# A change to a kernel

A Trainium2 kernel in raw Bass. Each change is traced through the code before it is run; then its result is given, and at the end why.

## The inputs

From the reference program:

~~~python
D_MODEL = 1024
BATCH = 1
SEQ = 256
DEPTH = 1
DEC_BATCH = 8
DEC_SEQ = 8
PAST_LEN = 2048
PAGE_SIZE = 128
HEAD_DIM = 64
MIX_WIDTH = D_MODEL
CONV_CH = MIX_WIDTH // 4
CONV_K = 31
NSA_HEADS = MIX_WIDTH // 2 // HEAD_DIM
NSA_KV_HEADS = max(1, NSA_HEADS // 4)
GQA_GROUP = NSA_HEADS // NSA_KV_HEADS
CMP_BLOCK = 64
SEL_BLOCK = 64
N_SEL = 16
WINDOW = 512
Q_BLOCK = 64
FORCE_SCORE = 1e4
RET_HEADS = MIX_WIDTH // 4 // HEAD_DIM
RET_CHUNK = 128
N_EXPERTS = 32
TOP_K = 4
D_FF = D_MODEL
SWIGLU_LIMIT = 7.0
SWIGLU_ALPHA = 1.702
MOE_BLOCK = 128
PLE_DIM = 256
DEEPNORM_ALPHA = (2 * DEPTH) ** 0.25
DEEPNORM_BETA = (8 * DEPTH) ** -0.25
LN_EPS = 1e-5
NEG_INF = -1e30
TINY = 1e-30
COL_CONV = 2 * CONV_CH
COL_Q = NSA_HEADS * HEAD_DIM
COL_KV = 6 * NSA_KV_HEADS * HEAD_DIM
COL_GATE = 3 * NSA_HEADS
COL_RET = 4 * RET_HEADS * HEAD_DIM
IN_COLS = COL_CONV + COL_Q + COL_KV + COL_GATE + COL_RET
kernel_name = 'hybrid_conv_nsa_retention_moe_decoder_step'
~~~

The reference program's inputs, by name, type and shape:

~~~text
x_prompt: float32 [1, 256, 1024]
x_sample: float32 [8, 8, 1024]
p_prompt: float32 [1, 1, 256, 256]
p_sample: float32 [1, 8, 8, 256]
cache_nsa_kv: float32 [1, 160, 128, 4, 2, 64]
cache_win_kv: float32 [1, 8, 512, 2, 2, 64]
state_ret: float32 [1, 8, 4, 64, 64]
state_conv: float32 [1, 8, 30, 256]
page_table: int32 [8, 16]
w_in: float32 [1, 1024, 2840]
w_out: float32 [1, 1024, 1024]
conv_w: float32 [1, 31, 256]
conv_b: float32 [1, 256]
conv_ln_g: float32 [1, 256]
conv_ln_b: float32 [1, 256]
ret_norm_g: float32 [1, 256]
ln1_g: float32 [1, 1024]
ln1_b: float32 [1, 1024]
w_router: float32 [1, 1024, 32]
b_router: float32 [1, 32]
w_up: float32 [1, 32, 1024, 2048]
b_up: float32 [1, 32, 2048]
w_down: float32 [1, 32, 1024, 1024]
b_down: float32 [1, 32, 1024]
w_ple: float32 [1, 256, 1024]
w_plg: float32 [1, 1024, 1024]
ln2_g: float32 [1, 1024]
ln2_b: float32 [1, 1024]
~~~

## The kernel

This version passes the check below. Parts that the changes do not touch are left out, as marked.

~~~python
import math
F = 4
D, NPR, NB, TS = 1024, 256, 8, 8
NSM = NB * TS
NT = NPR + NSM
KT = D // 128
HD, HEADS, KV, GQ = 64, 8, 2, 4
PAST, PAGE = 2048, 128
NPG = PAST // PAGE
WIN = 512
RH, CC, CK = 4, 256, 31
NE, TOPK, FF, PLE = 32, 4, 1024, 256
CAP = 128
ROUNDS = -(-NT // CAP)
ENTRY = 16
# ... lines 16 to 19 left out
MT = [128, 128, 64]
TQ, TCK, TSK, TWK, TRQ, TRK, TA, TG, TCV, TSV, TWV, TGATE, TRV, TRG = 0, 4, 5, 6, 7, 9, 11, 13, 15, 16, 17, 18, 19, 21
NTILE = 23
def const_layout():
# ... lines 24 to 28 left out
    for group in (sizes, late):
        at = 0
# ... lines 31 to 52 left out
    put("iota", np.tile(np.arange(128.0), (128, 1)))
# ... lines 54 to 124 left out
def build(nc, A, O):
# ... lines 126 to 128 left out
    f32, f32r, i32, u32 = mybir.dt.float32, mybir.dt.float32r, mybir.dt.int32, mybir.dt.uint32
    ALU, ACT, AX = mybir.AluOpType, mybir.ActivationFunctionType, mybir.AxisListType.X
    MUL, ADD, SUB, MAXOP = ALU.mult, ALU.add, ALU.subtract, ALU.max
    JOB = jobs()
    LAY, NCONST, NLATE, LATE = const_layout()
    TE, VE, SE, GE = nc.tensor, nc.vector, nc.scalar, nc.gpsimd
    ctx = ExitStack()
    with ctx:
        def sem(name):
            return ctx.enter_context(nc.semaphore(name))
        def many(name, n):
            return [sem(f"{name}{k}") for k in range(n)]
        SLOT = 2048
        YCOLS = 2 * D + 3 * 128
        SIZE = 52960 - 8 * SLOT - YCOLS
        with nc.sbuf_tensor("early", [128, 8 * SLOT], f32) as early_part, nc.sbuf_tensor("early_rows", [128, YCOLS], f32) as early_rows:
# ... lines 145 to 149 left out
        arena = ctx.enter_context(nc.sbuf_tensor("arena", [128, SIZE], f32))
        page_ids = ctx.enter_context(nc.sbuf_tensor("page_ids", [1, NB * NPG], i32))
        items_i = ctx.enter_context(nc.sbuf_tensor("items_i", [1, 1], i32))
# ... lines 153 to 156 left out
        y_dram = nc.dram_tensor("y_dram", [NT * TOPK, D], f32).ap()
        conv_w = ctx.enter_context(nc.sbuf_tensor("conv_w", [128, 2, CK + 1], f32))
        psum = ctx.enter_context(nc.psum_tensor("psum", [128, 8, 512], f32))
# ... lines 160 to 174 left out
        C0 = U0 + NTILE * NT
# ... lines 176 to 192 left out
        def const(name, *dims):
            o, n = LAY[name]
            return split((late_sb if name in LATE else early_sb)[:, o:o + n], dims or (n,))
        ident, ones = const("ident"), const("ones")
# ... lines 197 to 208 left out
        xc.at = X0 + 3072 + 4096
# ... lines 210 to 228 left out
        S, Qbd, Vnew = su.take(2688), su.take(NB, 64), su.take(128)
# ... lines 230 to 235 left out
        acc = Cut(U0, C0).take(3, D)
        h = Cut(U0 + 3 * D, C0).take(3, D)
        ln = Cut(R0, M0).take(2, D)
        ec = Cut(X0, SIZE)
        wr, br, hu, pT, xg = ec.take(KT, NE), ec.take(NE), ec.take(2 * FF), ec.take(2, NT), ec.take(D)
        gg, uu = ec.take(8, CAP), ec.take(8, CAP)
        bup = ec.take(NE, 16)
        NI = ROUNDS * NE
        Mk, G = ec.take(3, NE), ec.take(3, 3, NE)
        lg, top8, idxf, neg_top = ec.take(NE), ec.take(3, 8), ec.take(3, TOPK), ec.take(3)
        g4, gsum = ec.take(3, TOPK), ec.take(3)
        rank, past1, past2, flat = ec.take(3, TOPK), ec.take(3, TOPK), ec.take(3, TOPK), ec.take(3, TOPK)
        r1 = ec.take(8)
# ... lines 249 to 251 left out
        ln2 = split(hu, (2, D))
        choices = gg.rearrange("p a b -> p (a b)")
        onehot, weighted = (split(choices[:, n * 3 * TOPK * NE:(n + 1) * 3 * TOPK * NE], (3, TOPK, NE)) for n in range(2))
        act_sb = Cut(U0 + 6 * D, C0).take(8, CAP)
        slots = ec.take(NI, ENTRY).bitcast(i32)
        entries = ec.take(3, TOPK, ENTRY).bitcast(i32)
        chunk_in = [arena[:, k * SLOT:(k + 1) * SLOT] for k in range(4)] + [arena[:, R0:R0 + SLOT], arena[:, M0:M0 + SLOT]]
        assert SLOT <= KT * NT and SLOT == 2 * D
        many_i = page_ids
        bdn = hu[:, 0:D]
        sg = hu[:, D:2 * D]
# ... lines 263 to 270 stand in the diff
        const_in, late_in, x_in, ids_in = sem("const_in"), sem("late_in"), sem("x_in"), sem("ids_in")
        w_in_here, cmp_here, sel_here = many("w_in_here", 4), many("cmp_here", 2), many("sel_here", NB)
# ... lines 273 to 279 stand in the diff
        pgc_ready = sem("pgc_ready")
        s_max, s_exp, s_fac, s_scaled = sem("s_max"), sem("s_exp"), sem("s_fac"), sem("s_scaled")
        pmean_ready, pc_max, pc_exp, pc_ready = sem("pmean_ready"), sem("pc_max"), sem("pc_exp"), sem("pc_ready")
        p_max, p_exp, p_fac, p_scaled = sem("p_max"), sem("p_exp"), sem("p_fac"), sem("p_scaled")
        kd_ready, qd_ready, rets_ready = sem("kd_ready"), sem("qd_ready"), sem("rets_ready")
        ret_e, ret_done, convn_in, conv_sig, mix_ready = sem("ret_e"), sem("ret_done"), sem("convn_in"), sem("conv_sig"), sem("mix_ready")
        states_ready = sem("states_ready")
        h_ready, top_ready, top_exp, sig_e = sem("h_ready"), sem("top_ready"), sem("top_exp"), sem("sig_e")
        mask_ready, G_ready, items_ready, rank_ready = sem("mask_ready"), sem("G_ready"), sem("items_ready"), sem("rank_ready")
        w_here, hi_ready, lo_ready, chunk_used = many("w_here", 6), sem("hi_ready"), sem("lo_ready"), sem("chunk_used")
        act_hi_ready, act_lo_ready = sem("act_hi_ready"), sem("act_lo_ready")
        h_stored, slots_clear, entries_in, flat_ready = sem("h_stored"), sem("slots_clear"), sem("entries_in"), sem("flat_ready")
        slots_full, xg_clear, xg_here = sem("slots_full"), sem("xg_clear"), sem("xg_here")
# ... lines 293 to 299 stand in the diff
        y_ready, y_sent, y_here, y_out = sem("y_ready"), sem("y_sent"), many("y_here", 3 * TOPK), sem("y_out")
        rows_out, states_out, wincopy_out, conv_out = sem("rows_out"), sem("states_out"), sem("wincopy_out"), sem("conv_out")
        dve_step, act_step, pool_step, dve_loop, dve_tail = sem("dve_step"), sem("act_step"), sem("pool_step"), sem("dve_loop"), sem("dve_tail")
        def bank(job):
            return JOB[job] % 8
        def ps(job):
            return psum[:, bank(job), :]
# ... lines 307 to 313 left out
        def steps(eng, s, start=0):
            n = [0]
            def seen(ins):
                n[0] += 1
                ins.then_inc(s, 1)
                eng.wait_ge(s, start + n[0])
            seen.count = n
            return seen
        PER, SPLIT = 12, 11
# ... lines 323 to 325 left out
        def page_loader(eng):
            regs = [eng.alloc_register(f"page{n}") for n in range(4)]
            def page_loads(b, dst, part, here):
                with eng.Fori(0, NPG // 4) as k:
                    eng.load(regs, page_ids[0:1, bass.ds(k * 4 + b * NPG, 4)])
                    pages = [eng.snap(reg, min_val=0, max_val=A["pages"].shape[0] - 1) for reg in regs]
                    for n, page in enumerate(pages):
                        eng.dma_start(dst[:, bass.ds(k * 1024 + n * 256, 256)],
                                      A["pages"][bass.ds(page, 1), :, part * 256:part * 256 + 256].rearrange("a p n -> (a p) n"))\
                            .then_inc(here, 16)
# ... lines 336 to 338 left out
        def window_load(eng, b):
            eng.dma_start(win[:, b % 4], A["windows"][b]).then_inc(sel_here[b], 16)
        @block.sync
        def _(sp):
            sp.dma_start(page_ids[:, :], A["page_table"]).then_inc(ids_in, 16)
# ... lines 344 to 351 left out
            sp.dma_start(early_sb, A["early"]).then_inc(const_in, 16)
            sp.dma_start(slot_dram, A["empty"]).then_inc(slots_clear, 16)
# ... lines 354 to 366 left out
            sp.dma_start(w_plg, A["w_plg"]).then_inc(plg_in, 16)
            full(sp, ("o", 2))
            sp.dma_start(late_sb, A["late"]).then_inc(late_in, 16)
            sp.dma_start(s_in, A["state_ret"]).then_inc(sin_in, 16)
            sp.dma_start(w_ple, A["w_ple"]).then_inc(ple_in, 16)
# ... lines 372 to 378 stand in the diff
            sp.wait_ge(rows_out, 16 * 13)
            sp.wait_ge(conv_out, 48)
            full(sp, ("mx", 2))
            sp.dma_start(ln, A["ln"][:, 0:2]).then_inc(ln1_in, 16)
            sp.dma_start(wr, A["w_router"]).then_inc(moe_in, 16)
            sp.dma_start(br, A["b_router"]).then_inc(moe_in, 16)
            sp.dma_start(bup, A["b_up"]).then_inc(moe_in, 16)
# ... lines 386 to 391 stand in the diff
                if c < 8:
                    dst, src = chunk_in[buf], up[e, c] if isinstance(e, int) else up[bass.ds(e, 1), c].rearrange("e p n -> (e p) n")
                else:
                    dst = chunk_in[buf].rearrange("p (a n) -> p a n", a=2)
# ... lines 396 to 408 left out
            def next_weights(i, t, e, c, buf, last=False):
                if t == (3 if last else 11):
                    sp.wait_ge(chunk_used, i * PER + (8 + t + 1 + 3))
                else:
                    sp.wait_ge(lo_ready, i * SPLIT + (8 + t + 1))
# ... lines 414 to 429 left out
            n_items = sp.value_load(items_i[0:1, 0:1], min_val=NE, max_val=NI)
            def stream(r):
                first_loads(r)
                with sp.Fori(0, NE - 2) as e:
                    item_loads(r * NE + e, e)
                last_loads(r * NE + NE - 2)
            stream(0)
            for r in range(1, ROUNDS):
                with sp.If(n_items > r * NE):
                    for c in range(6):
                        i, t = (r * NE - 2, 10 + c) if c < 2 else (r * NE - 1, c - 2)
                        next_weights(i, t, 0, c, c, i == r * NE - 1)
# ... lines 442 to 451 stand in the diff
            def mm(out, lhsT, rhs, start, stop):
                return TE.matmul(out, lhsT, rhs, start=start, stop=stop, skip_group_check=True)
            def turn(out, in_):
                return TE.transpose(out, in_, ident[0:in_.shape[0], 0:in_.shape[0]])
            def close(ins, job):
                ins.then_inc(bank_full[bank(job)], 1)
# ... lines 458 to 503 left out
                close(mm(ps(job)[:, 0:32], const("headsum"), pcm, True, True), job)
# ... lines 505 to 533 left out
            for p in range(4):
# ... lines 535 to 551 left out
                pe.wait_ge(vnew_in, 32)
# ... lines 553 to 672 left out
            for z in range(2):
                job = ("ri", z)
                open_bank(pe, job)
                for hh in (z, z + 2):
                    for b in range(NB):
                        last = mm(ps(job)[0:64, hh * 64:hh * 64 + 64], q_wide[head(hh), hh // 2, b],
                                  s_in[head(hh), hh // 2, b], b == 0, b == NB - 1)
                close(last, job)
            for hp in range(2):
                job = ("rS_s", hp)
                open_bank(pe, job)
# ... lines 684 to 691 stand in the diff
                    open_bank(pe, job)
                    for k in range(2):
                        last = mm(ps(job)[0:MT[m], :], pT[:, k, tok(m)], w_ple[:, k, c * 512:c * 512 + 512], k == 0, k == 1)
# ... lines 695 to 772 left out
            for j in range(3):
                last = mm(ps(job)[:, 0:NE], ones[0:MT[j], :], Mk[0:MT[j], j], j == 0, j == 2)
# ... lines 775 to 778 left out
            open_bank(pe, job)
            pe.wait_ge(G_ready, 1)
            for m in range(3):
# ... lines 782 to 789 stand in the diff
                    open_bank(pe, job)
                    close(mm(ps(job)[0:MT[m], :], gate_parts[:, tok(m)], bias_parts[:, c * 512:c * 512 + 512], True, True), job)
            def turn_x(i):
                pe.wait_ge(xg_here, i * 16 + 16)
                for k in range(KT):
                    last = turn(psum[:, 6 + k // 4, (k % 4) * CAP:(k % 4 + 1) * CAP], xg[:, k * 128:k * 128 + 128])
                last.then_inc(x_turned, 1)
            def turn_hidden(i, many_slots, x_next, begin):
                pe.wait_ge(hu_ready, i * 4 + 4)
                pe.wait_ge(xlo_ready, x_next)
                with pe.If(many_slots > 0):
                    for s, to in ((0, 6), (1, 4)):
                        if s and not begin:
                            pe.wait_ge(y_ready, i)
                        for j in range(8):
                            last = turn(psum[:, to + j // 4, (j % 4) * CAP:(j % 4 + 1) * CAP], hu[:, 2 * j * 128 + s:2 * (j + 1) * 128:2])
                        last.then_inc(hu_turned, 1)
                with pe.If(many_slots < 1):
# ... lines 808 to 811 left out
                    last.then_inc(hu_turned, 2)
            def up_product(i, s, ready, many_slots):
                pe.wait_ge(xhi_ready, i + 1)
                pe.wait_ge(xlo_ready, i + 1)
                def product(passes):
                    for k in range(KT):
                        pe.wait_ge(hi_ready, ready + (k + 1))
                        for n_pass, (x, w) in enumerate(passes):
                            if w is w_lo:
                                pe.wait_ge(lo_ready, ready + (k + 1))
# ... lines 822 to 834 left out
            def down_product(i, first, many_slots):
                pe.wait_ge(act_hi_ready, i + 1)
                pe.wait_ge(act_lo_ready, i + 1)
# ... lines 838 to 840 left out
                def product(passes, rows):
                    for q in range(3):
                        at = (first + q) % 3
                        pe.wait_ge(hi_ready, ready + (q + 1))
                        for n_pass, (x, w) in enumerate(passes):
                            if w is w_lo:
                                pe.wait_ge(lo_ready, ready + (q + 1))
# ... lines 848 to 855 left out
                with pe.If(many_slots > 0):
                    product(((act_hi, w_hi), (act_lo, w_hi), (act_hi, w_lo)), CAP)
                with pe.If(many_slots < 1):
                    product(((act_hi, w_hi), (act_hi, w_lo)), HALF)
            def is_many(i):
                return pe.value_load(many_i[0:1, bass.ds(i, 1)], min_val=0, max_val=1)
            def item(i, begin, end):
                here = is_many(i)
                turn_hidden(i, here, i + 1 if end == NE else i + 2, begin)
                if end < NE:
                    up_product(i + 1, i * PER + 8, i * SPLIT + 8, is_many(i + 1))
                if end < NE - 1:
                    pe.wait_ge(turned_read, i * 2 + 2)
                    turn_x(i + 2)
# ... lines 870 to 878 stand in the diff
                item(i0, r == 0, 1)
                with pe.Fori(1, NE - 2) as e:
# ... lines 881 to 886 stand in the diff
            open_bank(pe, job)
            for n, k in enumerate((6, 7, 0, 1, 2, 3, 4, 5)):
                if n == 4:
# ... lines 890 to 892 left out
                for c in range(2):
                    last = mm(ps(job)[half[c], :], hT[:, k, tok(2)], w_plg[:, k, c * 512:c * 512 + 512], n == 0, n == KT - 1)
# ... lines 895 to 900 left out
            pe.wait_ge(items_ready, 1)
            n_items = pe.value_load(items_i[0:1, 0:1], min_val=NE, max_val=NI)
            stream(0)
# ... lines 904 to 909 stand in the diff
            def root(n, v):
                act.wait_ge(var_ready, n + 1)
                SE.activation(v, v, ACT.Sqrt).then_inc(std_ready, 1)
# ... lines 913 to 917 left out
            def tile_load(j):
                act.dma_start(w_in[:, j % 4], A["w_in"][j]).then_inc(w_in_here[j % 4], 16)
            act.dma_start(xT, A["xT"]).then_inc(x_in, 16)
            for j in range(4):
                tile_load(j)
            act.dma_start(convS[:, 0, :, 0:CK - 1], A["state_conv"][:, 0]).then_inc(conv_in, 16)
            act.dma_start(convS[:, 1, :, 0:CK - 1], A["state_conv"][:, 1]).then_inc(conv_in, 16)
            act.dma_start(conv_w[:, :, :], A["conv_w"]).then_inc(conv_in, 16)
            act.dma_start(vecs, A["vecs"]).then_inc(vec_in, 16)
            for j in range(NTILE):
                full(act, ("proj", j))
                scale = 0.125 if j in (TQ, TQ + 1, TQ + 2, TQ + 3, TRK, TRK + 1) else 1.0
                SE.activation(uT[:, j], ps(("proj", j))[:, 0:NT], ACT.Copy, scale=scale).then_inc(bank_free[bank(("proj", j))], 1)
# ... lines 931 to 946 left out
            act.dma_start(Vnew[0:64], kvR[0:64, 2, 5]).then_inc(vnew_in, 16)
            act.dma_start(Vnew[64:128], kvR[0:64, 2, 3]).then_inc(vnew_in, 16)
# ... lines 949 to 1031 left out
            SE.activation(bias_parts, bdn[0:3 * NE], ACT.Copy).then_inc(bias_hi, 1)
            for m in range(3):
                M = MT[m]
                act.wait_ge(top_ready, m + 1)
                SE.activation(g4[0:M, m], top8[0:M, m, 0:4], ACT.Exp, bias=neg_top[0:M, m:m + 1], accum_out=gsum[0:M, m:m + 1]).then_inc(top_exp, 1)
# ... lines 1037 to 1044 left out
            def rows_copy(i):
                act.wait_ge(x_turned, i + 1)
                SE.activation(x_hi.rearrange("p (a k) n -> p a (k n)", a=2), psum[:, 6:8, :], ACT.Copy).then_inc(xhi_ready, 1)
            def last_squash():
# ... lines 1049 to 1052 left out
                SE.activation(sg[0:64, 512:D], ps(job)[64:128], ACT.Sigmoid).then_inc(bank_free[bank(job)], 1)
# ... lines 1054 to 1057 left out
            def high(s, at, buf):
                act.wait_ge(w_here[buf], s // 6 * 16 + 16)
                act.wait_ge(chunk_used, s + 1)
                SE.activation(w_hi[:, at], chunk_in[buf], ACT.Copy).then_inc(hi_ready, 1)
            def hidden_copy(i, used):
                for n in range(4):
                    if n < 3:
                        act.wait_ge(up_done, i * 3 + (n + 1))
                    else:
                        act.wait_ge(chunk_used, used + 3)
                    SE.activation(hu[0:CAP, n * 512:n * 512 + 512], psum[0:CAP, n, :], ACT.Copy).then_inc(hu_ready, 1)
            def is_many(i):
                return act.value_load(many_i[0:1, bass.ds(i, 1)], min_val=0, max_val=1)
            def result_copy(i, used, many_slots):
                with act.If(many_slots > 0):
                    act.wait_ge(chunk_used, used + 3)
                    act.wait_ge(y_sent, i * 16 + 16)
                    SE.activation(y_rows[:, 0:512], psum[:, 4, :], ACT.Copy).then_inc(y_half, 1)
                    SE.activation(y_rows[:, 512:D], psum[:, 5, :], ACT.Copy).then_inc(y_ready, 1)
                with act.If(many_slots < 1):
                    act.wait_ge(chunk_used, used + 3)
                    act.wait_ge(y_sent, i * 16 + 16)
                    SE.activation(y_low.rearrange("p (c n) -> p c n", c=2), psum[HALF:CAP, 4:6, :], ACT.Copy).then_inc(y_half, 1)
            def squash(i, many_slots):
                with act.If(many_slots > 0):
                    act.wait_ge(g_ready, i + 1)
                    SE.activation(act_sb, gg, ACT.Sigmoid, scale=SALPHA).then_inc(e_ready, 1)
                with act.If(many_slots < 1):
                    act.wait_ge(g_ready, i + 1)
                    SE.activation(act_sb[:, :, 0:HALF], gg[:, :, 0:HALF], ACT.Sigmoid, scale=SALPHA).then_inc(e_ready, 1)
            def hidden_high(i, many_slots):
                with act.If(many_slots > 0):
                    act.wait_ge(act_ready, i + 1)
                    SE.activation(act_hi, act_sb, ACT.Copy).then_inc(act_hi_ready, 1)
                with act.If(many_slots < 1):
                    act.wait_ge(act_ready, i + 1)
                    SE.activation(act_hi[:, :, 0:HALF], act_sb[:, :, 0:HALF], ACT.Copy).then_inc(act_hi_ready, 1)
            def item(i, begin, end):
                s = i * PER + 8
                n = PER if end < NE else 4
                def part(t):
                    act.wait_ge(w_here[(8 + t) % 6], i * 32 + ((8 + t) // 6 * 16 + 16))
                    act.wait_ge(chunk_used, s + (t + 1))
                    SE.activation(w_hi[:, (8 + t) % 3], chunk_in[(8 + t) % 6], ACT.Copy).then_inc(hi_ready, 1)
                for t in range(3):
                    part(t)
                if not begin:
                    result_copy(i - 1, s, is_many(i - 1))
                here = is_many(i)
                if n == 4:
                    squash(i, here)
                    hidden_high(i, here)
                    result_copy(i, s + 4, here)
                    return
                part(3)
                squash(i, here)
                part(4)
                hidden_high(i, here)
                for t in range(5, 10):
                    part(t)
                hidden_copy(i + 1, s + 8)
                part(10)
                if end < NE - 1:
                    rows_copy(i + 2)
            def stream(r):
                i0 = r * NE
                for c in range(3):
# ... lines 1125 to 1128 left out
                    high(i0 * PER + c, c % 3, c % 6)
                if r:
                    rows_copy(i0)
                for c in range(3, 8):
                    high(i0 * PER + c, c % 3, c % 6)
                hidden_copy(i0, i0 * PER + 8)
                rows_copy(i0 + 1)
                item(i0, True, 1)
                with act.Fori(1, NE - 2) as e:
                    item(i0 + e, False, 2)
                item(i0 + NE - 2, False, NE - 1)
                item(i0 + NE - 1, False, NE)
            stream(0)
            act.wait_ge(items_ready, 1)
            n_items = act.value_load(items_i[0:1, 0:1], min_val=NE, max_val=NI)
            for r in range(1, ROUNDS):
                with act.If(n_items > r * NE):
                    stream(r)
            for m in range(3):
                M = MT[m]
                spare, mean = gg[0:M].rearrange("p a b -> p (a b)"), y_mu[0:M, m:m + 1]
                act.wait_ge(sum_ready, m + 1)
                SE.activation(spare, acc[0:M, m], ACT.Copy, scale=-1.0 / D, accum_out=mean).then_inc(y_mean, 1)
                act.wait_ge(y_mean, m + 1)
                SE.activation(spare, acc[0:M, m], ACT.Square, bias=mean, accum_out=y_sq[0:M, m:m + 1]).then_inc(square_ready, 1)
# ... lines 1154 to 1156 left out
        def _(dve):
# ... lines 1158 to 1218 left out
            VE.tensor_tensor(gtmp, ps(("gates",))[:, 0:96].rearrange("p (a b) -> p a b", a=4),
                             const("headmask").unsqueeze(1).to_broadcast([128, 4, 24]), MUL).then_inc(bank_free[bank(("gates",))], 1)
# ... lines 1221 to 1224 left out
            def add_bias(p):
                if p:
                    full(dve, ("pt", p - 1, 5))
                for c in range(6):
# ... lines 1229 to 1231 left out
                        last = VE.tensor_tensor(S[:, 0:512], ps(job), const("tabwin"), ADD)
                    elif c == 1:
                        last = VE.tensor_tensor(S[:, 512:640], ps(job)[:, 0:128], const("tabnew", 4, 128)[:, p], ADD)
                    else:
                        at = 640 + 512 * (c - 2)
# ... lines 1237 to 1244 left out
            def compressed(p):
                job = ("sc", p)
                full(dve, job)
                VE.tensor_tensor(st, ps(job)[:, 0:32], const("tabcmp"), ADD).then_inc(bank_free[bank(job)], 1)
# ... lines 1249 to 1339 left out
            VE.tensor_tensor(pcs, pcs, mc8.unsqueeze(2).to_broadcast([128, 16, 4]), SUB).then_inc(pc_max, 1)
# ... lines 1341 to 1371 left out
            def weigh(c, decay):
                M = MT[c]
                for z in range(2):
                    job = ("att", c, z)
                    full(dve, job)
                    VE.tensor_tensor(attT[0:M, z::2, 0:M], ps(job)[0:M].rearrange("p (h e) -> p h e", h=RH)[:, z::2, 0:M],
                                     decay[0:M, z::2], MUL).then_inc(bank_free[bank(job)], 1)
# ... lines 1379 to 1390 left out
            for c in range(2):
# ... lines 1392 to 1395 left out
                if c:
                    full(dve, ("ro", 0, 1))
                    VE.tensor_tensor(q_dec, uT[:, TRQ:TRQ + 2, 128:256], const("qdec", 2, 128), MUL).then_inc(qd_ready, 1)
# ... lines 1399 to 1467 left out
            VE.memset(xg, 0.0).then_inc(xg_clear, 1)
# ... lines 1469 to 1472 left out
            for m in range(3):
# ... lines 1474 to 1498 left out
                VE.scalar_tensor_tensor(out=t, in0=t, scalar=rstd2[0:M], in1=ln[0:M, 1], op0=MUL, op1=ADD).then_inc(h_ready, 1)
# ... lines 1500 to 1514 left out
            def place(m):
# ... lines 1516 to 1520 left out
                at = rank[0:M, m]
# ... lines 1522 to 1534 left out
            def gated_embedding(m):
                M = MT[m]
                for c in range(2):
# ... lines 1538 to 1540 left out
                    VE.tensor_tensor(acc[0:M, m, cols], sg[0:M, 0:512], ple[m][0:M, cols], MUL).then_inc(sig_e, 1)
# ... lines 1542 to 1555 left out
            for n in range(ROUNDS):
                last = VE.tensor_scalar(many_f[:, n * NE:(n + 1) * NE], ps(job)[:, 0:NE], float(CAP * n + HALF), None, ALU.is_gt)
            seen(last)
            seen(VE.tensor_copy(many_i[0:1, 0:NI + 8], many_f[0:1]))
            VE.tensor_tensor(folder, ident[:, 0:HALF], ident[:, HALF:CAP], ADD).then_inc(folder_ready, 1)
            VE.tensor_reduce(r1[:, 3:4], ps(job)[:, 0:NE], AX, MAXOP).then_inc(bank_free[bank(job)], 1)
            freed(dve, job)
            seen(VE.tensor_scalar(lg[:, 0:ROUNDS], const("iota")[:, 0:ROUNDS], float(CAP), r1[:, 3:4], MUL, ALU.is_lt))
            seen(VE.tensor_reduce(r1[:, 4:5], lg[:, 0:ROUNDS], AX, ADD))
            seen(VE.tensor_scalar(r1[:, 4:5], r1[:, 4:5], float(NE), None, MUL))
            VE.tensor_copy(items_i[0:1, 0:1], r1[0:1, 4:5]).then_inc(items_ready, 1)
            dve.wait_ge(top_exp, 3)
            seen(VE.reciprocal(gsum, gsum))
            seen(VE.tensor_tensor(g4, g4, gsum.unsqueeze(2).to_broadcast([128, 3, TOPK]), MUL))
            seen(VE.tensor_tensor(by_choice(weighted), by_choice(onehot),
# ... lines 1571 to 1579 stand in the diff
            VE.tensor_copy(gate_parts, gates[0:3 * NE]).then_inc(gates_hi, 1)
# ... lines 1581 to 1587 stand in the diff
                M = MT[m]
                for c in range(2):
                    job = ("bd", m, c)
                    full(dve, job)
                    a = acc[0:M, m, c * 512:c * 512 + 512]
# ... lines 1593 to 1600 left out
            dve.wait_ge(G_ready, 1)
# ... lines 1602 to 1607 left out
            VE.memset(r1[:, 6:7], 0.0).then_inc(chunk_used, 3)
            def low(ready, at, buf):
                dve.wait_ge(hi_ready, ready + 1)
                VE.tensor_tensor(w_lo[:, at], chunk_in[buf], w_hi[:, at].bitcast(f32), SUB).then_inc(lo_ready, 1)
            def is_many(i):
                return dve.value_load(many_i[0:1, bass.ds(i, 1)], min_val=0, max_val=1)
            def rows_low(i, many_slots):
                turned = psum[:, 6:8, :].rearrange("p a (k n) -> p (a k) n", n=CAP)
                with dve.If(many_slots > 0):
                    dve.wait_ge(xhi_ready, i + 1)
                    VE.tensor_tensor(x_lo, turned, x_hi.bitcast(f32), SUB).then_inc(xlo_ready, 1)
                with dve.If(many_slots < 1):
                    dve.wait_ge(xhi_ready, i + 1)
                    VE.tensor_tensor(x_hi[:, :, HALF:], turned[:, :, 0:HALF], x_hi[:, :, 0:HALF].bitcast(f32), SUB).then_inc(xlo_ready, 1)
            LINKS = 10
            def hidden_rows(i, e, many_slots):
                bias = bup[:, bass.ds(e, 1)].rearrange("p a (s j) -> p (a s) j", s=2)
                def rows(cols, n, gate_at, up_at, gate_turned):
                    g, u = gg[:, :, cols], uu[:, :, cols]
                    dve.wait_ge(hu_turned, i * 2 + gate_turned)
                    VE.tensor_tensor(g, gate_at, bias[:, 0].unsqueeze(2).to_broadcast([128, 8, n]), ADD).then_inc(turned_read, 1)
                    dve.wait_ge(hu_turned, i * 2 + 2)
# ... lines 1630 to 1650 left out
            def hidden_low(i, many_slots):
                with dve.If(many_slots > 0):
                    dve.wait_ge(act_hi_ready, i + 1)
                    VE.tensor_tensor(act_lo, act_sb, act_hi.bitcast(f32), SUB).then_inc(act_lo_ready, 1)
                with dve.If(many_slots < 1):
                    dve.wait_ge(act_hi_ready, i + 1)
                    VE.tensor_tensor(act_hi[:, :, HALF:], act_sb[:, :, 0:HALF], act_hi[:, :, 0:HALF].bitcast(f32), SUB).then_inc(act_lo_ready, 1)
            def result_sum(i, many_slots):
                with dve.If(many_slots < 1):
                    dve.wait_ge(y_half, i + 1)
                    VE.tensor_tensor(y_rows[0:HALF].rearrange("p (c n) -> p c n", c=2), psum[0:HALF, 4:6, :],
                                     y_low.rearrange("p (c n) -> p c n", c=2), ADD).then_inc(y_ready, 1)
            def item(i, e, begin, end):
                n = PER if end < NE else 4
                here = is_many(i)
                def part(t):
                    low(i * SPLIT + (8 + t), (8 + t) % 3, (8 + t) % 6)
                for t in range(3):
                    part(t)
                if not begin:
                    result_sum(i - 1, is_many(i - 1))
                hidden_rows(i, e, here)
# ... lines 1673 to 1679 stand in the diff
                part(4)
                hidden_low(i, here)
                for t in range(5, 11):
                    part(t)
                if end < NE - 1:
                    rows_low(i + 2, is_many(i + 2))
            def stream(r):
                i0 = r * NE
                for c in range(3):
                    low(i0 * SPLIT + c, c % 3, c % 6)
                if r:
                    rows_low(i0, is_many(i0))
                else:
                    last_gated_embedding()
                for c in range(3, 8):
                    low(i0 * SPLIT + c, c % 3, c % 6)
                rows_low(i0 + 1, is_many(i0 + 1))
                item(i0, 0, True, 1)
                with dve.Fori(1, NE - 2) as e:
# ... lines 1699 to 1704 stand in the diff
            stream(0)
# ... lines 1706 to 1718 stand in the diff
            def spread_of(m):
                dve.wait_ge(square_ready, m + 1)
                v = y_sq[0:MT[m], m:m + 1]
                VE.tensor_scalar(v, v, 1.0 / D, EPS, MUL, ADD).then_inc(var2_ready, 1)
            def norm_rows(m):
                M, a = MT[m], acc[0:MT[m], m]
                dve.wait_ge(std2_ready, m + 1)
                v = y_std[0:M, m:m + 1]
# ... lines 1727 to 1737 stand in the diff
            norm_rows(2)
        @block.gpsimd
        def _(pool):
            seen = steps(pool, pool_step)
# ... lines 1742 to 1764 left out
            pool.dma_start(O["win_s"][:, 0:WIN - TS], A["cache_win"][:, TS:WIN]).then_inc(wincopy_out, 16)
# ... lines 1766 to 1775 left out
            freed(pool, ("rS", 1))
            pool.dma_start(O["ret_p"], S2).then_inc(states_out, 16)
            freed(pool, ("rS_s", 0))
# ... lines 1779 to 1785 stand in the diff
                    pool.indirect_dma_start(out=slot_dram, out_offset=bass.IndirectOffsetOnAxis(ap=flat_i[0:MT[m], m, k:k + 1], axis=0),
                                            in_=entries[0:MT[m], m, k], in_offset=None).then_inc(slots_full, 16)
            pool.wait_ge(slots_full, 16 * 3 * TOPK)
# ... lines 1789 to 1795 stand in the diff
                                        bounds_check=NT - 1, oob_is_err=False).then_inc(xg_here, 16)
            def scatter(i):
                pool.wait_ge(y_ready, i + 1)
                pool.indirect_dma_start(out=y_dram, out_offset=bass.IndirectOffsetOnAxis(ap=slots[:, i, 1:2].bitcast(u32), axis=0),
                                        in_=y_rows, in_offset=None, bounds_check=NT * TOPK - 1, oob_is_err=False).then_inc(y_sent, 16)
            def stream(r):
                i0 = r * NE
                if r:
                    pool.wait_ge(x_turned, i0)
                gather(i0)
                for e in range(1, NE):
                    pool.wait_ge(x_turned, i0 + e)
                    gather(i0 + e)
# ... lines 1809 to 1815 stand in the diff
            for r in range(1, ROUNDS):
                with pool.If(n_items > r * NE):
                    stream(r)
            for m in range(3):
                pool.wait_ge(y_out, m + 1)
                pool.dma_start(O["y"][m * 128:m * 128 + MT[m]], acc[0:MT[m], m]).then_inc(y_stored, 16)
# ... lines 1822 to 1827 left out
def lay_out(x):
# ... lines 1829 to 1834 left out
    at = {}
    o = 0
    for name, n in (("a", 256), ("g", 256), ("q", 512), ("kv", 768), ("gate", 24), ("rq", 256), ("rk", 256), ("rv", 256), ("rg", 256)):
        at[name] = w[:, o:o + n]
# ... lines 1839 to 1864 left out
    out = dict(
# ... lines 1866 to 1874 left out
        ln=spread(np.stack([a["ln1_g"][0], a["ln1_b"][0], a["ln2_g"][0], a["ln2_b"][0]])),
# ... lines 1876 to 1880 left out
def kernel(**inputs):
# ... lines 1882 to 1887 left out
    A = {k: nc.dram_tensor(f"in_{k}", v.shape, mybir.dt.from_np(v.dtype), kind="ExternalInput").ap() for k, v in arrays.items()}
# ... lines 1889 to 1900 left out
~~~

## The check

Each version is built for the chip and then run in the instruction-level simulator with its race detector on. The run must end, and the outputs must be finite and agree with the reference within bounds. A version can fail by a data race, a semaphore race, a deadlock, NaN or inf, wrong values, a read of memory that it has not written, or a refusal by the build. The simulator fills memory that was never written with NaN and refuses most reads of bytes that still belong to an earlier tile. The race detector takes semaphore waits and drains, with what follows from them, as order. Queue order serves between TensorE's matmuls and transposes, except in the row-tile case below; on another engine it does not order a compute instruction's write after an earlier compute instruction's read, whatever the distance. It also counts as data races, when nothing orders them, two engines on one PSUM bank and 32-partition quadrant, reads included; two matmuls from different row tiles of one tiling mode into one bank and quadrant; and two Pool instructions in which different Q7 cores both read or both write the same 16 partitions, the cores being counted from each operand's start partition. A wait on an engine's compute instruction covers its earlier compute instructions. Most reads of SBUF or PSUM bytes last written under another tensor's name are refused, padding included.

## Change 1, to the kernel above

~~~diff
--- before.py
+++ after.py
@@ -263,8 +263,13 @@
         assert ec.at <= SIZE
         y_rows, y_low = y_part[:, 0:D], y_part[0:HALF, D:2 * D]
         ple = [y_part[:, 0:D], y_part[:, D:2 * D], uu.rearrange("p a b -> p (a b)")]
-        y_tok = [[arena[0:MT[m], at + k * D:at + (k + 1) * D] for k in range(TOPK)] for m, at in enumerate((0, 2 * SLOT))]
-        y_tok += [[chunk_in[4 + k // 2][0:MT[2], k % 2 * D:(k % 2 + 1) * D] for k in range(TOPK)]]
+        sel = arena[:, C0 + LAY["lower"][0]:C0 + LAY["lower"][0] + 3 * 128].rearrange("p (m n) -> p m n", m=3)
+        assert LAY["headsum"][0] + 128 == LAY["lower"][0] + 3 * 128 and LAY["tabwin"][0] + 2 * D <= NCONST
+        spare_rows = [arena[:, at:at + D] for at in (C0 + LAY["tabwin"][0], C0 + LAY["tabwin"][0] + D)]
+        y_tok = [[arena[:, k * D:(k + 1) * D] for k in range(TOPK)],
+                 [h[:, 0], h[:, 1], h[:, 2], spare_rows[0]],
+                 [spare_rows[1][0:64], xg[0:64], chunk_in[2][0:64, 0:D], chunk_in[2][0:64, D:2 * D]]]
+        diag = pT.rearrange("p a b -> p (a b)")[0:64, 0:TOPK * 64].rearrange("p (k n) -> p k n", k=TOPK)
         x_hi, x_lo, act_hi, act_lo = (x_split[:, k].rearrange("p (k n) -> p k n", k=8) for k in range(4))
         bias_parts, gate_parts = x_split[0:3 * NE, 2], x_split[0:3 * NE, 3, 0:NT]
         bank_full, bank_free = many("bank_full", 8), many("bank_free", 8)
@@ -273,7 +278,7 @@
         batch_means = sem("batch_means")
         conv_in, vec_in, wout_in, plg_in, ple_in = sem("conv_in"), sem("vec_in"), sem("wout_in"), sem("plg_in"), sem("ple_in")
         sin_in, xrow_in, ln1_in, ln2_in, moe_in = sem("sin_in"), sem("xrow_in"), sem("ln1_in"), sem("ln2_in"), sem("moe_in")
-        vnew_in, pT_in = sem("vnew_in"), sem("pT_in")
+        vnew_in = sem("vnew_in")
         conv_e, conv_ready = sem("conv_e"), sem("conv_ready")
         gsig_ready, qbd_ready = sem("gsig_ready"), sem("qbd_ready")
         means_ready, cmp_max, cmp_exp, pcm_ready = sem("means_ready"), sem("cmp_max"), sem("cmp_exp"), sem("pcm_ready")
@@ -293,7 +298,8 @@
         x_turned, xhi_ready, xlo_ready = sem("x_turned"), sem("xhi_ready"), sem("xlo_ready")
         up_done, hu_ready, folder_ready, y_half = sem("up_done"), sem("hu_ready"), sem("folder_ready"), sem("y_half")
         hu_turned, turned_read, g_ready, e_ready, act_ready = sem("hu_turned"), sem("turned_read"), sem("g_ready"), sem("e_ready"), sem("act_ready")
-        bias_hi, bias_ready, gates_hi, gates_ready = sem("bias_hi"), sem("bias_ready"), sem("gates_hi"), sem("gates_ready")
+        bias_hi, gates_hi, gates_ready = sem("bias_hi"), sem("gates_hi"), sem("gates_ready")
+        sel_ready, last_full, last_read, weighed = sem("sel_ready"), sem("last_full"), sem("last_read"), sem("weighed")
         wo_shifted, plg_used = sem("wo_shifted"), sem("plg_used")
         sum_ready, square_ready, var2_ready, std2_ready, y_mean = sem("sum_ready"), sem("square_ready"), sem("var2_ready"), sem("std2_ready"), sem("y_mean")
         y_stored, var_ready, std_ready = sem("y_stored"), sem("var_ready"), sem("std_ready")
@@ -372,7 +378,7 @@
             full(sp, ("o", 3))
             sp.dma_start(w_out, A["w_out"]).then_inc(wout_in, 16)
             full(sp, ("po", 1, 3))
-            sp.dma_start(pT, A["pT"]).then_inc(pT_in, 16)
+            sp.dma_start(pT, A["pT"]).then_inc(ple_in, 16)
             freed(sp, ("rS_s", 1))
             sp.dma_start(acc[:, 0:2], A["x_rows"][0:256].rearrange("(m p) d -> p m d", p=128)).then_inc(xrow_in, 16)
             sp.dma_start(acc[0:64, 2], A["x_rows"][256:320]).then_inc(xrow_in, 16)
@@ -386,6 +392,9 @@
             for n in range(3):
                 sp.dma_start(bdn[n * NE:(n + 1) * NE, :], A["b_down"]).then_inc(moe_in, 16)
             sp.dma_start(entries, A["entries"]).then_inc(entries_in, 16)
+            sp.wait_ge(xg_clear, 1)
+            for n in range(NT * TOPK // 128):
+                sp.dma_start(y_dram[n * 128:n * 128 + 128], xg).then_inc(slots_clear, 16)
             up = A["w_up"].rearrange("e (k p) n -> e k p n", p=128)
             down = A["w_down"].rearrange("e (k a p) n -> e k p a n", p=128, a=2)
             def weights_to(e, c, buf):
@@ -442,10 +451,12 @@
                     stream(r)
             sp.wait_ge(hu_turned, n_items * 2)
             sp.dma_start(ln2, A["ln"][:, 2:4]).then_inc(ln2_in, 16)
-            sp.wait_ge(y_sent, n_items * 16 + 16)
+            sp.wait_ge(y_sent, n_items * 16)
             rows = y_dram.rearrange("(t k) d -> t k d", k=TOPK)
             for m in range(3):
                 for k in range(TOPK):
+                    if m == 2 and k == 2:
+                        sp.wait_ge(lo_ready, n_items * SPLIT - 2)
                     sp.dma_start(y_tok[m][k], rows[m * 128:m * 128 + MT[m], k]).then_inc(y_here[m * TOPK + k], 16)
         @block.tensor
         def _(pe):
@@ -684,8 +695,7 @@
                 for hh in (2 * hp, 2 * hp + 1):
                     last = mm(ps(job)[head(hh), :], kd[0:64, hh * 64:hh * 64 + 64], v_wide[0:64, hh], True, True)
                 close(last, job)
-            pe.wait_ge(ple_in, 16)
-            pe.wait_ge(pT_in, 16)
+            pe.wait_ge(ple_in, 32)
             for m in range(3):
                 for c in range(2):
                     job = ("ple", m, c)
@@ -782,8 +792,7 @@
                 last = turn(ps(job)[0:3 * NE, tok(m)], G[0:MT[m], m].rearrange("p a b -> p (a b)"))
             close(last, job)
             embedding_gate(1)
-            pe.wait_ge(gates_ready, 1)
-            pe.wait_ge(bias_ready, 1)
+            pe.wait_ge(gates_ready, 2)
             for m in range(3):
                 for c in range(2):
                     job = ("bd", m, c)
@@ -870,9 +879,20 @@
                 if not begin:
                     pe.wait_ge(y_ready, i)
                 down_product(i, 16 if end < NE else 8, here)
+            def last_rows(r):
+                i = r * NE + NE - 1
+                pe.wait_ge(sel_ready, 2 * r + 2)
+                pe.wait_ge(y_ready, i + 1)
+                for m, at in enumerate((0, 2, 4)):
+                    for c in range(2):
+                        last = mm(psum[0:MT[m], at + c, :], sel[:, m, 0:MT[m]], y_rows[:, c * 512:c * 512 + 512], True, True)
+                    if m < 2:
+                        last.then_inc(last_full, 1)
+                last.then_inc(last_full, 1)
             def stream(r):
                 i0 = r * NE
                 if r:
+                    pe.wait_ge(last_read, 3 * r)
                     turn_x(i0)
                 up_product(i0, i0 * PER, i0 * SPLIT, is_many(i0))
                 turn_x(i0 + 1)
@@ -881,6 +901,7 @@
                     item(i0 + e, False, 2)
                 item(i0 + NE - 2, False, NE - 1)
                 item(i0 + NE - 1, False, NE)
+                last_rows(r)
             last_on = {bank(job): job for job in JOB}
             job = ("plg", 2, 0)
             assert last_on[6] != job and last_on[7] != job
@@ -904,6 +925,12 @@
             for r in range(1, ROUNDS):
                 with pe.If(n_items > r * NE):
                     stream(r)
+            pe.wait_ge(G_ready, 2)
+            for k in range(TOPK):
+                pe.wait_ge(y_here[2 * TOPK + k], 16)
+                for c in range(2):
+                    last = mm(psum[0:64, 6 + c, :], diag[:, k], y_tok[2][k][:, c * 512:c * 512 + 512], k == 0, k == TOPK - 1)
+            last.then_inc(weighed, 1)
         @block.scalar
         def _(act):
             seen = steps(act, act_step)
@@ -1571,9 +1598,12 @@
                                   g4.rearrange("p m k -> p (m k)").unsqueeze(2).to_broadcast([128, 3 * TOPK, NE]), MUL))
             seen(VE.tensor_reduce(G[:, :, 0], weighted.rearrange("p m k e -> p m e k"), AX, ADD))
             VE.tensor_copy(G[:, :, 1:3], G[:, :, 0:1].to_broadcast([128, 3, 2, NE])).then_inc(G_ready, 1)
+            for k in range(TOPK):
+                last = VE.tensor_scalar(diag[:, k], ident[0:64, 0:64], g4[0:64, 2, k:k + 1], None, MUL)
+            last.then_inc(G_ready, 1)
             dve.wait_ge(bias_hi, 1)
             third = slice(2 * NE, 3 * NE)
-            VE.tensor_tensor(bias_parts[third], bdn[third], bias_parts[third].bitcast(f32), SUB).then_inc(bias_ready, 1)
+            VE.tensor_tensor(bias_parts[third], bdn[third], bias_parts[third].bitcast(f32), SUB).then_inc(gates_ready, 1)
             gated_embedding(0)
             full(dve, ("GT",))
             gates = ps(("GT",))[:, 0:NT]
@@ -1581,7 +1611,7 @@
             dve.wait_ge(gates_hi, 1)
             second = slice(NE, 2 * NE)
             VE.tensor_tensor(gate_parts[second], gates[second], gate_parts[second].bitcast(f32), SUB).then_inc(gates_ready, 1)
-            dve.wait_ge(gates_ready, 1)
+            dve.wait_ge(gates_ready, 2)
             VE.memset(r1[:, 6:7], 0.0).then_inc(bank_free[bank(("GT",))], 1)
             gated_embedding(1)
             def add_bias_rows(m):
@@ -1673,7 +1703,6 @@
                 if n == 4:
                     hidden_product(i, here)
                     hidden_low(i, here)
-                    result_sum(i, here)
                     return
                 part(3)
                 hidden_product(i, here)
@@ -1699,6 +1728,31 @@
                     item(i0 + e, e, False, 2)
                 item(i0 + NE - 2, NE - 2, False, NE - 1)
                 item(i0 + NE - 1, NE - 1, False, NE)
+                last = i0 + NE - 1
+                VE.tensor_copy(r1[:, 5:6], slots[:, last, 0:1].bitcast(u32)).then_inc(sel_ready, 1)
+                dve.wait_ge(sel_ready, 2 * r + 1)
+                for m in range(3):
+                    ins = VE.tensor_scalar(sel[:, m], const("iota"), float(128 * m), r1[:, 5:6], ADD, ALU.is_equal)
+                ins.then_inc(sel_ready, 1)
+                with dve.If(n_items < (r + 1) * NE + 1):
+                    weigh_first()
+                result_sum(last, is_many(last))
+                for m in range(3):
+                    add_last(r, m)
+            def weigh(m, k):
+                M = MT[m]
+                dve.wait_ge(y_here[m * TOPK + k], 16)
+                return VE.scalar_tensor_tensor(out=acc[0:M, m], in0=y_tok[m][k], scalar=g4[0:M, m, k:k + 1], in1=acc[0:M, m], op0=MUL, op1=ADD)
+            def weigh_first():
+                for k in range(TOPK):
+                    weigh(0, k).then_inc(dve_tail, 1)
+                    dve.wait_ge(dve_tail, k + 1)
+            def add_last(r, m):
+                M, at = MT[m], (0, 2, 4)[m]
+                dve.wait_ge(last_full, 3 * r + m + 1)
+                a = acc[0:M, m].rearrange("p (c n) -> p c n", c=2)
+                VE.scalar_tensor_tensor(out=a, in0=psum[0:M, at:at + 2, :], scalar=G[0:M, m, 0, NE - 1:NE], in1=a, op0=MUL, op1=ADD)\
+                    .then_inc(last_read, 1)
             rows_low(0, is_many(0))
             dve.wait_ge(items_ready, 1)
             n_items = dve.value_load(items_i[0:1, 0:1], min_val=NE, max_val=NI)
@@ -1706,13 +1760,11 @@
             for r in range(1, ROUNDS):
                 with dve.If(n_items > r * NE):
                     stream(r)
-            tail = steps(dve, dve_tail)
-            dve.wait_ge(ln2_in, 16)
+            tail = steps(dve, dve_tail, TOPK)
+            dve.wait_ge(last_read, 1)
             def weigh_choices(m):
-                M = MT[m]
                 for k in range(TOPK):
-                    dve.wait_ge(y_here[m * TOPK + k], 16)
-                    last = VE.scalar_tensor_tensor(out=acc[0:M, m], in0=y_tok[m][k], scalar=g4[0:M, m, k:k + 1], in1=acc[0:M, m], op0=MUL, op1=ADD)
+                    last = weigh(m, k)
                     if k < TOPK - 1:
                         tail(last)
                 last.then_inc(sum_ready, 1)
@@ -1727,11 +1779,14 @@
                 tail(VE.reciprocal(v, v))
                 tail(VE.scalar_tensor_tensor(out=a, in0=a, scalar=y_mu[0:M, m:m + 1], in1=ln2[0:M, 0], op0=ADD, op1=MUL))
                 VE.scalar_tensor_tensor(out=a, in0=a, scalar=v, in1=ln2[0:M, 1], op0=MUL, op1=ADD).then_inc(y_out, 1)
-            weigh_choices(0)
+            dve.wait_ge(ln2_in, 16)
+            VE.memset(r1[:, 5:6], 0.0).then_inc(sum_ready, 1)
             weigh_choices(1)
             spread_of(0)
             norm_rows(0)
-            weigh_choices(2)
+            dve.wait_ge(weighed, 1)
+            a = acc[0:64, 2].rearrange("p (c n) -> p c n", c=2)
+            VE.tensor_tensor(a, psum[0:64, 6:8, :], a, ADD).then_inc(sum_ready, 1)
             spread_of(1)
             norm_rows(1)
             spread_of(2)
@@ -1779,7 +1834,7 @@
             freed(pool, ("rS_s", 1))
             pool.dma_start(O["ret_s"], s_in).then_inc(states_out, 16)
             pool.wait_ge(entries_in, 16)
-            pool.wait_ge(slots_clear, 16)
+            pool.wait_ge(slots_clear, 16 + NT * TOPK // 128 * 16)
             for m in range(3):
                 pool.wait_ge(flat_ready, m + 1)
                 for k in range(TOPK):
@@ -1789,7 +1844,6 @@
             pool.dma_start(slots, slot_dram.rearrange("(p n) c -> p n c", p=CAP)).then_inc(y_sent, 16)
             pool.wait_ge(y_sent, 16)
             pool.wait_ge(h_stored, 48)
-            pool.wait_ge(xg_clear, 1)
             def gather(i):
                 pool.indirect_dma_start(out=xg, out_offset=None, in_=h_dram,
                                         in_offset=bass.IndirectOffsetOnAxis(ap=slots[:, i, 0:1].bitcast(u32), axis=0),
@@ -1809,7 +1863,6 @@
                     if e >= 2:
                         scatter(i0 + e - 2)
                 scatter(i0 + NE - 2)
-                scatter(i0 + NE - 1)
             stream(0)
             pool.wait_ge(items_ready, 1)
             n_items = pool.value_load(items_i[0:1, 0:1], min_val=NE, max_val=NI)
~~~

### Trace

1. The hunks in order.
- `y_tok` moves to chunk buffers 0–2, `h`, `spare_rows` and `xg`; `sel` is laid over `lower`..`headsum`, and `diag` over `pT`.
- `pT_in` is folded into `ple_in`, and `bias_ready` into `gates_ready`. New: `sel_ready`, `last_full`, `last_read`, `weighed`.
- SP zero-fills `y_dram` from `xg` with 10 DMAs on `slots_clear`. Its final `y_sent` wait drops by 16, and a `lo_ready` wait appears before `y_tok[2][2]`.
- PE gains `last_rows` (banks 0–5) and the `diag` products (banks 6–7).
- DVE builds `diag` and `sel`, moves the last `result_sum`, and adds `weigh_first`, `add_last` and a new tail.
- Pool waits for 176 on `slots_clear` and drops its `xg_clear` wait and the last scatter of each round.

2. Zero fill. NT*TOPK = 1280 rows, 1280/128 = 10 DMAs, 16 + 160 = 176, which equals Pool's wait. SP's `sp.wait_ge(xg_clear, 1)` orders the memset before the DMAs. Pool's 176 orders the reads of `xg` before the first gather, so the removed Pool wait is replaced. The full total is waited for, so no partial count can pass. Rows of expert 31 stay zero in DRAM. Closed.

3. Merged counts. `w_ple` and `pT` give `ple_in` 32, and PE waits for 32. The bias subtraction gives `gates_ready` 1 and the gate subtraction 2; PE and DVE wait for 2. Closed. Semaphores grow by two net.

4. `y_sent` with one round, n_items = 32. The slots load gives 16, scatters 0..30 give 31*16, total 512. SP waits 32*16 = 512, and the last `result_copy`, i = 31, waits 31*16+16 = 512. It closes. With two rounds, item 32 waits for 528 while only 512 has been sent, and scatter 32 waits for that item's `y_ready`: a hang. It needs an expert with more than 128 of 320 tokens, where the mean is 40, so it is a hazard for other inputs and an unlikely one here.

5. Are the chunk buffers free? The last item uses t = 0..3, buffers 2,3,4,5. Buffers 0 and 1 last served item 30 (t = 10 and 11), which is used up before `y_ready` 31, scatter 30 and `y_sent` 512. Buffer 2 is t = 0 of item 31. `lo_ready` ends at 8 + 31*11 + 3 = 352, and t = 0 completes at 350 = `n_items * SPLIT - 2`, exactly the new wait. `low` itself waits for `hi_ready`, so the ACT read is covered. `xg` was read by `turn_x(31)` in item 29, and the `h` store is covered by `pool.wait_ge(h_stored, 48)`. Closed.

6. `sel`, `spare_rows` and `diag`. The constant layout between those names is left out; the asserts bound it, and `lower`, `headsum` and `tabwin` are used before the expert stream. `diag` overwrites `pT` after DVE has waited for the later rank job of PE, which covers the `ple` products. `G_ready` 2 orders `diag` before PE's final products. Closed as far as printed.

7. `last_rows`. `sel[p, m, n]` is 1 where slot p holds token 128m+n, so the product gathers expert 31's rows and `G[..., NE-1]` weights them. With few slots only `y_rows[0:64]` is fresh. Are rows 64–127 NaN? `ple[0]` is `y_part[:, 0:D]` with 128 rows, so they hold finite old data, and a slot with no token should match no column. Banks 0–3: the hidden copies were waited for through `hu_ready`. Banks 4–5: the last reader raises `y_ready`, which `pe.wait_ge(y_ready, i + 1)` awaits. `add_last` reads banks 0–1, 2–3, 4–5 only after its own `last_full` value, while PE has moved to other banks. The final products use banks 6–7, whose DVE reads precede `act_ready`, and thus the down product. No bank conflict.

8. Deadlock in the moved `result_sum`? `weigh_first` waits for `y_here[0..3]`, which need SP past `hu_turned` 64 and `y_sent` 512. Those need `y_ready` 31, raised before DVE reaches this place, and nothing there needs `y_ready` 32. It closes. `dve_tail` reaches 4 in `weigh_first`, and `steps(dve, dve_tail, TOPK)` starts at 4. Consistent.

9. `acc[:, 0]`. The four `weigh(0, k)` each wait for `dve_tail`, then `add_last(0, 0)` updates the rows. `dve.wait_ge(last_read, 1)` waits for that instruction, and the memset then raises `sum_ready` to 1 for ACT. Closed.

10. `acc[:, 1]`. The DVE queue in the tail of round 0 is: `add_last(0,0)` (`last_read` 1), `add_last(0,1)` (2), `add_last(0,2)` (3), wait `last_read` 1, wait `ln2_in`, memset of `r1[:, 5:6]`, then `weigh(1, 0)`. `add_last(0,1)` reads and writes `acc[0:128, 1]`; `weigh(1, 0)` reads and writes the same bytes. What orders them?
- `last_read >= 1` is met by `add_last(0,0)` and covers only that instruction and earlier ones.
- `add_last(0,2)` waits for `last_full` 3, from PE, and PE waits for no `last_read` in round 0.
- `y_here[4]` comes from SP's load, which depends on nothing after `add_last(0,1)`; `ln2_in` likewise.
- The memset raises `sum_ready`, but DVE does not wait on that before `weigh(1, 0)`; the first `tail` wait comes after `weigh(1, 0)`.
So the write of `weigh(1, 0)` follows the read by `add_last(0,1)` with queue order alone. The check states that queue order on an engine other than TensorE does not order a write after an earlier read, whatever the distance. The two intervening DVE instructions do not help. The Trainium skill's vector page likewise says that the DRAIN does not make a same-engine read-after-write safe, though an intervening operation removed staleness there. The pair is unordered on every schedule.

11. `acc[:, 2]`. `weigh_choices(1)` has `tail` waits, each covering `add_last(0,2)`, before the add from banks 6–7; `weighed` orders PE. `sum_ready` then runs 1, 2, 3 as ACT expects. Closed.

12. Weighing. The second-round hang of step 4 depends on the data and is improbable. The unordered pair on `acc[0:128, 1]` is met on every run that reaches the tail; the values would probably be right, but the race detector speaks first. The forecast is a data race between `add_last(0, 1)` and `weigh(1, 0)`, with the remaining doubt in how the detector treats this same-engine pair.

Verdict before the run: it fails with a data race (chance of passing: 33 in 100).

### Result

The version failed with a data race.

~~~text
RaceCondition: Single-core race (core 0)
READ(arena) without proper synchronization with prior op WRITE(arena) which is DVE instruction #1227, but this READ is only synchronized with DVE instructions through #1226.
Prior Instruction I-11350 : DVE TensorScalarPtr wait:S[last_full]>=2 out=[dt.float32@arena_set+9216:[[34144, 128], [1, 1024]]] in=[dt.float32@psum_set+1024:[[4096, 128], [1, 1024]], dt.float32@arena_set+29967:[[34144, 128], [1, 1]], dt.float32@arena_set+9216:[[34144, 128], [1, 1024]]] op0=AluOpType.mult reverse0=False op1=AluOpType.add reverse1=False apply_transpose=False is_tensor_scalar_addr=False is_scalar_tensor_tensor=True is_tensor_tensor_scan=False negate_second_output=False  update:S[last_read]++1
Current Instruction I-12644 : DVE TensorScalarPtr wait:S[y_here4]>=16 out=[dt.float32@arena_set+9216:[[34144, 128], [1, 1024]]] in=[dt.float32@arena_set+11264:[[34144, 128], [1, 1024]], dt.float32@arena_set+30203:[[34144, 128], [1, 1]], dt.float32@arena_set+9216:[[34144, 128], [1, 1024]]] op0=AluOpType.mult reverse0=False op1=AluOpType.add reverse1=False apply_transpose=False is_tensor_scalar_addr=False is_scalar_tensor_tensor=True is_tensor_tensor_scan=False negate_second_output=False  update:S[dve_tail]++1
~~~

## Trying a fix

Step 10 found this fault: I-11350, which waits for `last_full` 2, is `add_last(0, 1)`, DVE #1227; I-12644, on `y_here4`, is `weigh(1, 0)`, synchronized only through #1226. A wait for `3 * r + 3` closing each round covers all three updates, whichever round is last.

~~~diff
--- before.py
+++ after.py
@@ -1740,4 +1740,5 @@
                 for m in range(3):
                     add_last(r, m)
+                dve.wait_ge(last_read, 3 * r + 3)
             def weigh(m, k):
                 M = MT[m]
~~~

Three `add_last` calls per round raise `last_read` to `3 * r + 3`, so DVE issues nothing of the tail before all have completed, and `weigh(1, 0)` is ordered. PE raises `last_full` 3 without waiting for DVE in between, so no deadlock arises. The old wait for 1 becomes redundant. The remaining risk is a fault later in the new tail, around the `diag` products or the reused rows, and the data-dependent second round of step 4; neither looks likely. Chance of passing: 85 in 100.

The patched version ran through, but was refused by a rule of the check.

~~~text
negative_wait: it waits on a semaphore against a negative constant, or a register that may be negative, for which a chip waits for ever: leave such a wait out: ['SP_tmp_1499']
~~~

### A second try, on top of the first

The first try's fault is gone: the run went through, and a refusal that it hid now shows. The message names one SP register, `SP_tmp_1499`, that a wait uses and that may be negative. The likely source is `sp.wait_ge(lo_ready, n_items * SPLIT - 2)`, the only printed wait of SP that the change gave a subtraction from a register. With `n_items` at least 32 its value is at least 350, so the refusal concerns the form of the computed bound. A repair has to drop the subtraction and still cover chunk t = 0 of the last item. Each round raises `lo_ready` by 8 + 31*11 + 3 = 352 = 32*11, so `n_items * SPLIT` is the exact final total: it is reached, and it covers the read of buffer 2.

~~~diff
--- before.py
+++ after.py
@@ -457,5 +457,5 @@
                 for k in range(TOPK):
                     if m == 2 and k == 2:
-                        sp.wait_ge(lo_ready, n_items * SPLIT - 2)
+                        sp.wait_ge(lo_ready, n_items * SPLIT)
                     sp.dma_start(y_tok[m][k], rows[m * 128:m * 128 + MT[m], k]).then_inc(y_here[m * TOPK + k], 16)
         @block.tensor
~~~

The bound is now a plain product, the same form as `n_items * 2` and `n_items * 16` in waits of SP that were not named. The two further counts come from t = 1 and t = 2 of the last item, which DVE runs before `weigh_first` and without need of `y_tok[2][2]`, so no cycle arises. What remains is the chance that the named register belongs to another wait, which looks small because the message lists only one. Chance of passing: 91 in 100.

The patched version passed the check.

The run confirms that the race and the refusal are gone; it was not made on a chip. The patch cures the race and leaves `dve.wait_ge(last_read, 1)` redundant. The memset that raises the first `sum_ready` is now issued only once all three `add_last` have completed, and the `y_tok[2][2]` load after two further counts of `lo_ready`. Still to mend is step 4's second round: even if no earlier wait hung, `y_sent` would end a two-round run at 1008, but SP waits for `n_items * 16` = 1024. That `SP_tmp_1499` came from the subtraction is borne out.

## Why change 1 failed

The rule of the race comes from the check and its message: a DVE read of what an earlier DVE instruction wrote needs a semaphore wait that covers that write, or a drain. Before the change no `add_last` stood there, and the `tail` waits of `weigh_choices(0)` came ahead of `weigh_choices(1)`.

The second fault has its own rule, also from the check: a wait's bound may not be a negative constant or a register that may be negative. The value here was at least 350, so a chip would not have waited for ever on it: the second try mends no fault of the chip and only quiets the check.

For a chip the race is unclear. The Trainium skill says that the DRAIN does not make a same-engine read after a write safe, and that AWS's compiler also wants a semaphore. Yet one intervening DVE operation removed the staleness it measured, and here `add_last(0, 2)` and a memset stand between.

The trace in hindsight. The forecast was right, and step 10 decided it with the right pair and the right threshold. It closes on a write after a read, while the message reports a read after a write: the same missing wait.

The result settles step 12's doubt whether the detector objects to this same-engine pair. Its guess that the values would be right was not run.

Step 5 got the count of 350 right but missed that the check would refuse the bound as one that may be negative; the race hid this until the first try. Step 9's wait for `last_read` 1 orders `add_last(0, 0)` when there is one round; in a later round that count is already met, and before `weigh(1, 0)` only the wait of the first try covers the round's updates. Step 4's hang (528 awaited, 512 sent in a second round) stands in the patched version by its printed lines, and no run reached it. Step 6 rested on left-out layout lines.

To carry over. When several instructions on one engine other than TensorE each raise one semaphore, and a later instruction there reads what they wrote or writes what they read, check that the wait's threshold counts the last of them it depends on, not the first. Check too that a bound computed from a register cannot be taken for negative.
